# Attention, feed-forward and weight-split work moved from the Pool engine to the Vector engine

A Trainium2 kernel in Tile, reviewed for correctness before it was run.

## The reference

~~~python
import math
import jax, jax.numpy as jnp
from jax import lax
import numpy as np
D_MODEL = 1024
BATCH = 1
SEQ = 512
DEPTH = 2
GRID_W = 64
CTX_LEN = 256
N_Q_HEADS = 8
N_KV_HEADS = 2
GQA_GROUP = N_Q_HEADS // N_KV_HEADS
HEAD_DIM = 128
ATTN_WIDTH = N_Q_HEADS * HEAD_DIM
KV_WIDTH = N_KV_HEADS * HEAD_DIM
ROPE_THETA = 10000.0
ROPE_FREQS = HEAD_DIM // 4
Q_BLOCK = 128
ATTN_SCALE = 1.0 / math.sqrt(HEAD_DIM)
GMLP_WIDTH = D_MODEL
GMLP_GROUPS = 4
GMLP_GROUP_DIM = GMLP_WIDTH // GMLP_GROUPS
CHUNK = 128
CONV_WIDTH = D_MODEL
CONV_KERNEL = 31
CONV_PAD = CONV_KERNEL // 2
N_BRANCHES = 3
D_FF = 4 * D_MODEL
EPS = 1e-6
Q_OFF = 0
K_OFF = Q_OFF + ATTN_WIDTH
V_OFF = K_OFF + KV_WIDTH
GU_OFF = V_OFF + KV_WIDTH
GV_OFF = GU_OFF + GMLP_WIDTH
CG_OFF = GV_OFF + GMLP_WIDTH
GATE_OFF = CG_OFF + 2 * CONV_WIDTH
IN_COLS = GATE_OFF + N_BRANCHES * D_MODEL
kernel_name = 'hybrid_gqa_gmlp_conformer_dit_block'
def rms_norm(x, g):
    xf = x.astype(jnp.float32)
    y = xf * lax.rsqrt(jnp.mean(xf * xf, axis=-1, keepdims=True) + EPS)
    return (y * g.astype(jnp.float32)).astype(x.dtype)
def layer_norm(x, g, b):
    xf = x.astype(jnp.float32)
    mu = jnp.mean(xf, axis=-1, keepdims=True)
    var = jnp.mean(jnp.square(xf - mu), axis=-1, keepdims=True)
    y = (xf - mu) * lax.rsqrt(var + EPS)
    return (y * g.astype(jnp.float32) + b.astype(jnp.float32)).astype(x.dtype)
def modulate(h, shift, scale):
    return h * (1.0 + scale) + shift
def axial_rope_tables(n_rows):
    row = jnp.repeat(jnp.arange(n_rows), GRID_W).astype(jnp.float32)
    col = jnp.tile(jnp.arange(GRID_W), n_rows).astype(jnp.float32)
    inv = ROPE_THETA ** (-jnp.arange(ROPE_FREQS, dtype=jnp.float32) / ROPE_FREQS)
    ang = jnp.concatenate([row[:, None] * inv, col[:, None] * inv], axis=-1)
    return jnp.cos(ang), jnp.sin(ang)
def apply_rope(x, cos, sin):
    half = HEAD_DIM // 2
    x1, x2 = x[..., :half], x[..., half:]
    c = cos[None, :, None, :].astype(x.dtype)
    s = sin[None, :, None, :].astype(x.dtype)
    return jnp.concatenate([x1 * c - x2 * s, x2 * c + x1 * s], axis=-1)
def q_heads(p, q_norm_g):
    B, L, _ = p.shape
    return rms_norm(p[..., Q_OFF:K_OFF].reshape(B, L, N_Q_HEADS, HEAD_DIM), q_norm_g)
def kv_heads(pkv, k_norm_g):
    B, L, _ = pkv.shape
    k = rms_norm(pkv[..., :KV_WIDTH].reshape(B, L, N_KV_HEADS, HEAD_DIM), k_norm_g)
    v = pkv[..., KV_WIDTH:].reshape(B, L, N_KV_HEADS, HEAD_DIM)
    return k, v
def gqa_attend(q, k, v):
    s = jnp.einsum('bqhgd,bkhd->bhgqk', q, k).astype(jnp.float32) * ATTN_SCALE
    p = jax.nn.softmax(s, axis=-1).astype(v.dtype)
    return jnp.einsum('bhgqk,bkhd->bqhgd', p, v)
def latent_attention(q, k_all, v_all):
    B, S = q.shape[0], q.shape[1]
    nb = S // Q_BLOCK
    qb = q.reshape(B, nb, Q_BLOCK, N_KV_HEADS, GQA_GROUP, HEAD_DIM).transpose(1, 0, 2, 3, 4, 5)
    ob = lax.map(lambda qi: gqa_attend(qi, k_all, v_all), qb)
    return ob.transpose(1, 0, 2, 3, 4, 5).reshape(B, S, ATTN_WIDTH)
def chunk_spatial_gate(u, v, ws, bs):
    B, L, _ = v.shape
    nc = L // CHUNK
    vg = v.reshape(B, nc, CHUNK, GMLP_GROUPS, GMLP_GROUP_DIM)
    sv = jnp.einsum('gpq,bnqgc->bnpgc', ws, vg) + bs.T[None, None, :, :, None]
    return u * sv.reshape(B, L, GMLP_WIDTH)
def conformer_conv(a, conv_w, conv_b, norm_g, norm_b, w_o):
    gl = a[..., :CONV_WIDTH] * jax.nn.sigmoid(a[..., CONV_WIDTH:])
    y = lax.conv_general_dilated(gl, conv_w[:, None, :], window_strides=(1,),
                                 padding=[(CONV_PAD, CONV_PAD)],
                                 dimension_numbers=('NWC', 'WIO', 'NWC'),
                                 feature_group_count=CONV_WIDTH) + conv_b
    y = jax.nn.silu(layer_norm(y, norm_g, norm_b))
    return y @ w_o
def mixer_merge(p, attn, w_attn_o, gmlp_norm_g, gmlp_ws, gmlp_bs, w_gmlp_o,
                conv_w, conv_b, conv_norm_g, conv_norm_b, w_conv_o, w_out):
    a_out = attn @ w_attn_o
    gu = jax.nn.gelu(p[..., GU_OFF:GV_OFF])
    gv = rms_norm(jax.nn.gelu(p[..., GV_OFF:CG_OFF]), gmlp_norm_g)
    g_out = chunk_spatial_gate(gu, gv, gmlp_ws, gmlp_bs) @ w_gmlp_o
    c_out = conformer_conv(p[..., CG_OFF:GATE_OFF], conv_w, conv_b, conv_norm_g, conv_norm_b, w_conv_o)
    gates = jax.nn.sigmoid(p[..., GATE_OFF:])
    ga = gates[..., :D_MODEL]
    gg = gates[..., D_MODEL:2 * D_MODEL]
    gc = gates[..., 2 * D_MODEL:]
    return (ga * a_out + gg * g_out + gc * c_out) @ w_out
def sq_relu_mlp(h, w1, w2):
    return jnp.square(jax.nn.relu(h @ w1)) @ w2
def setup_inputs(seed: int = 0) -> dict:
    key = jax.random.key(seed)
    ks = jax.random.split(key, 32)
    f32 = jnp.float32
    def nrm(k, shape, scale):
        return jax.random.normal(k, shape, f32) * scale
    def gain(k, shape):
        return 1.0 + 0.1 * jax.random.normal(k, shape, f32)
    L = DEPTH
    return {
        'x': nrm(ks[0], (BATCH, SEQ, D_MODEL), 1.0),
        'c': nrm(ks[1], (BATCH, D_MODEL), 1.0),
        'ctx': nrm(ks[2], (BATCH, CTX_LEN, D_MODEL), 1.0),
        'c_ctx': nrm(ks[3], (D_MODEL,), 1.0),
        'ada_w': nrm(ks[4], (L, D_MODEL, 6 * D_MODEL), 0.5 * D_MODEL ** -0.5),
        'ada_b': nrm(ks[5], (L, 6 * D_MODEL), 0.02),
        'mix_pre_g': gain(ks[6], (L, D_MODEL)),
        'mix_post_g': gain(ks[7], (L, D_MODEL)),
        'w_in': nrm(ks[8], (L, D_MODEL, IN_COLS), D_MODEL ** -0.5),
        'q_norm_g': gain(ks[9], (L, HEAD_DIM)),
        'k_norm_g': gain(ks[10], (L, HEAD_DIM)),
        'w_attn_o': nrm(ks[11], (L, ATTN_WIDTH, D_MODEL), ATTN_WIDTH ** -0.5),
        'gmlp_norm_g': gain(ks[12], (L, GMLP_WIDTH)),
        'gmlp_ws': nrm(ks[13], (L, GMLP_GROUPS, CHUNK, CHUNK), CHUNK ** -0.5),
        'gmlp_bs': gain(ks[14], (L, GMLP_GROUPS, CHUNK)),
        'w_gmlp_o': nrm(ks[15], (L, GMLP_WIDTH, D_MODEL), GMLP_WIDTH ** -0.5),
        'conv_w': nrm(ks[16], (L, CONV_KERNEL, CONV_WIDTH), CONV_KERNEL ** -0.5),
        'conv_b': nrm(ks[17], (L, CONV_WIDTH), 0.02),
        'conv_norm_g': gain(ks[18], (L, CONV_WIDTH)),
        'conv_norm_b': nrm(ks[19], (L, CONV_WIDTH), 0.02),
        'w_conv_o': nrm(ks[20], (L, CONV_WIDTH, D_MODEL), CONV_WIDTH ** -0.5),
        'w_out': nrm(ks[21], (L, D_MODEL, D_MODEL), D_MODEL ** -0.5),
        'ffn_pre_g': gain(ks[22], (L, D_MODEL)),
        'ffn_post_g': gain(ks[23], (L, D_MODEL)),
        'w_ff1': nrm(ks[24], (L, D_MODEL, D_FF), D_MODEL ** -0.5),
        'w_ff2': nrm(ks[25], (L, D_FF, D_MODEL), D_FF ** -0.5),
    }
def reference(x, c, ctx, c_ctx, ada_w, ada_b, mix_pre_g, mix_post_g, w_in, q_norm_g, k_norm_g,
              w_attn_o, gmlp_norm_g, gmlp_ws, gmlp_bs, w_gmlp_o, conv_w, conv_b, conv_norm_g,
              conv_norm_b, w_conv_o, w_out, ffn_pre_g, ffn_post_g, w_ff1, w_ff2):
    B, S, _ = x.shape
    n_ctx = ctx.shape[1]
    ROWS = S // GRID_W
    cos, sin = axial_rope_tables(ROWS)
    xc = ctx
    for l in range(DEPTH):
        last = l == DEPTH - 1
        mod = (jax.nn.silu(c) @ ada_w[l] + ada_b[l])[:, None, :]
        sh1, sc1, g1, sh2, sc2, g2 = jnp.split(mod, 6, axis=-1)
        modc = jax.nn.silu(c_ctx) @ ada_w[l] + ada_b[l]
        shc1, scc1, gc1, shc2, scc2, gc2 = jnp.split(modc, 6, axis=-1)
        h = modulate(rms_norm(x, mix_pre_g[l]), sh1, sc1)
        hc = modulate(rms_norm(xc, mix_pre_g[l]), shc1, scc1)
        p = h @ w_in[l]
        q = apply_rope(q_heads(p, q_norm_g[l]), cos, sin)
        k, v = kv_heads(p[..., K_OFF:GU_OFF], k_norm_g[l])
        k = apply_rope(k, cos, sin)
        if last:
            kc, vc = kv_heads(hc @ w_in[l][:, K_OFF:GU_OFF], k_norm_g[l])
        else:
            pc = hc @ w_in[l]
            qc = q_heads(pc, q_norm_g[l])
            kc, vc = kv_heads(pc[..., K_OFF:GU_OFF], k_norm_g[l])
        k_all = jnp.concatenate([kc, k], axis=1)
        v_all = jnp.concatenate([vc, v], axis=1)
        attn = latent_attention(q.reshape(B, S, N_KV_HEADS, GQA_GROUP, HEAD_DIM), k_all, v_all)
        y = mixer_merge(p, attn, w_attn_o[l], gmlp_norm_g[l], gmlp_ws[l], gmlp_bs[l], w_gmlp_o[l],
                        conv_w[l], conv_b[l], conv_norm_g[l], conv_norm_b[l], w_conv_o[l], w_out[l])
        x = x + g1 * rms_norm(y, mix_post_g[l])
        h2 = modulate(rms_norm(x, ffn_pre_g[l]), sh2, sc2)
        x = x + g2 * rms_norm(sq_relu_mlp(h2, w_ff1[l], w_ff2[l]), ffn_post_g[l])
        if not last:
            attn_c = gqa_attend(qc.reshape(B, n_ctx, N_KV_HEADS, GQA_GROUP, HEAD_DIM), kc, vc)
            yc = mixer_merge(pc, attn_c.reshape(B, n_ctx, ATTN_WIDTH), w_attn_o[l], gmlp_norm_g[l],
                             gmlp_ws[l], gmlp_bs[l], w_gmlp_o[l], conv_w[l], conv_b[l],
                             conv_norm_g[l], conv_norm_b[l], w_conv_o[l], w_out[l])
            xc = xc + gc1 * rms_norm(yc, mix_post_g[l])
            hc2 = modulate(rms_norm(xc, ffn_pre_g[l]), shc2, scc2)
            xc = xc + gc2 * rms_norm(sq_relu_mlp(hc2, w_ff1[l], w_ff2[l]), ffn_post_g[l])
    return x
_drawn_inputs = setup_inputs
def setup_inputs(seed=0):
    import zlib
    import numpy as np
    out = dict(_drawn_inputs(seed))
    spreads = {}
    factors = {'ctx': 4.688, 'q_norm_g': 8.0, 'k_norm_g': 8.0, 'conv_b': 7.95, 'conv_norm_b': 8.0}
    for name, (base, spread) in spreads.items():
        noise = np.random.default_rng([zlib.crc32(name.encode()), seed]).standard_normal(out[name].shape)
        drawn = base * np.exp(spread * noise) if base else spread * noise
        out[name] = __import__('jax').numpy.asarray(drawn.astype(out[name].dtype))
    for name, factor in factors.items():
        out[name] = (out[name] * factor).astype(out[name].dtype)
    return out
~~~

## The kernel before

This version passed the check below.

Parts that the change does not touch are left out, as marked.

~~~python
import math
from contextlib import ExitStack, contextmanager
import numpy as np
import concourse.bass as bass
import concourse.tile as tile
from concourse import mybir
from concourse.masks import make_identity
from concourse._compat import with_exitstack
F32 = mybir.dt.float32
F32R = mybir.dt.float32r
I32 = mybir.dt.int32
BF16 = mybir.dt.bfloat16
AF = mybir.ActivationFunctionType
ALU = mybir.AluOpType
AX = mybir.AxisListType
P = 128
D = 1024
KB = D // P
SEQ = 512
CTX = 256
T0 = SEQ + CTX
DEPTH = 2
HD = 128
SCALE = 1.0 / math.sqrt(HD)
Q0, K0, V0, GU0, GV0, CA0, CB0, GATE0 = 0, 1024, 1280, 1536, 2560, 3584, 4608, 5632
TAPS = 31
PAD = 15
# ... lines 28 to 30 left out
GLU_EARLY = [0, 1]
GLU_BESIDE = [(1, 3, 5, 7), (1, 3, 5)]
GLU_LATE = [(0, 2), (0, 2)]
CONV_GATES = [(0, 5, 1), (1, 4, 1)]
MODS_STEPS = 2
UP_AHEAD = 6
JOINT_DOWN = [1, 0]
EPS = 1e-6
def _rope_constants():
    rows = SEQ // 64
    row = np.repeat(np.arange(rows), 64).astype(np.float32)
    col = np.tile(np.arange(64), rows).astype(np.float32)
# ... lines 43 to 46 left out
def trunk_kernel(ctx: ExitStack, tc: tile.TileContext, x, c, ctx_in, c_ctx, ada_w, ada_b, mix_pre_g, mix_post_g,
# ... lines 48 to 51 left out
    cst = ctx.enter_context(tc.tile_pool(name="cst", bufs=1))
    outer = ctx.enter_context(tc.tile_pool(name="outer", bufs=1))
    psp = ctx.enter_context(tc.tile_pool(name="psp", bufs=1, space=bass.MemoryType.PSUM))
    dram = ctx.enter_context(tc.tile_pool(name="dram", bufs=1, space=bass.MemoryType.DRAM))
# ... lines 56 to 59 left out
    def ps2():
        return psp.tile([P, 1024], F32, tag="ps", bufs=3, name=nm("ps"))
    half_banks = [None]
    def ps1():
        if half_banks[0] is None:
            return ps2()[:, 0:512]
        return half_banks[0].tile([P, 512], F32, tag="pq", bufs=2, name=nm("pq"))
# ... lines 67 to 69 left out
    def stage(name, raw=0, singles=True):
        with tc.tile_pool(name=nm(name), bufs=1) as pool, \
                tc.tile_pool(name=nm(name + "_b"), bufs=1, space=bass.MemoryType.PSUM) as banks:
# ... lines 73 to 79 left out
    def o_(shape, tag, bufs, dt=F32):
        return outer.tile(shape, dt, tag=tag, bufs=bufs, name=nm(tag))
    def t_(shape, tag, bufs, dt=F32):
        return stage_pool[0].tile(shape, dt, tag=tag, bufs=bufs, name=nm(tag))
    ident = cst.tile([P, P], F32, name="ident")
    make_identity(nc, ident)
    eps = cst.tile([P, 1], F32, name="eps")
    nc.gpsimd.memset(eps, EPS)
    by_act = [False]
    means = cst.tile([P, P], F32, name="means")
    nc.gpsimd.memset(means, 1.0 / D)
    pick = cst.tile([P, 2, 32], F32, name="pick")
# ... lines 92 to 94 left out
    ACT_E, DVE_E, SP_E = mybir.EngineType.Activation, mybir.EngineType.DVE, mybir.EngineType.SP
# ... lines 96 to 130 left out
    def raw_tile(shape):
# ... lines 132 to 135 left out
        return o_(shape, "wraw", 2)
    def wload(src, nk, ncols, pool_lo=False):
        raw = raw_tile([P, nk, ncols])
        nc.sync.dma_start(raw, src.rearrange("(k p) c -> p k c", p=P))
# ... lines 140 to 150 left out
    def gemm_t(ps, w, xs, T, c0=0, parts=None):
        whi, wlo = w
        nk = len(xs)
        for k in range(nk):
            xhi, xlo = xs[k]
            for j, (wt, xt) in enumerate(((whi, xhi), (whi, xlo), (wlo, xhi))):
                for s0, n, d0 in parts or segs(T):
                    nc.tensor.matmul(ps[:, d0:d0 + n], wt[:, k, c0:c0 + P], xt[:, s0:s0 + n],
                                     start=k == 0 and j == 0, stop=k == nk - 1 and j == 2)
    def gemm_n(o, tok0, ws, xs):
        wk = []
        for hi, lo in ws:
# ... lines 163 to 165 left out
        for k in range(nk):
            xhi, xlo = xs[k]
            whi, wlo = wk[k]
            for j, (xt, wt) in enumerate(((xhi, whi), (xhi, wlo), (xlo, whi))):
                nc.tensor.matmul(o, xt[:, tok0:tok0 + P], wt, start=k == 0 and j == 0, stop=k == nk - 1 and j == 2)
    def wload_n(src, pool_lo=False):
        return [wload(src[0:512], 4, 256, pool_lo), wload(src[512:1024], 4, 256, pool_lo)]
    def wload_kv(l, pool_lo, tiles=range(4)):
        return [wload(w_in[l][k * 256:(k + 1) * 256, K0:K0 + 512], 2, 512, pool_lo) for k in tiles]
    bg = []
# ... lines 176 to 193 left out
    c2 = cst.tile([P, KB, 32], F32, name="c2")
    for l in range(DEPTH):
        mods.append(cst.tile([P, 6, KB, 2], F32, name=f"mod{l}"))
        Gd.append(dram.tile([2, 2, D], F32, name=f"gd{l}"))
    cos_sb = cst.tile([P, 4, 64], F32, name="cos_sb")
    sin_sb = cst.tile([P, 4, 64], F32, name="sin_sb")
# ... lines 200 to 207 left out
    def parameters():
# ... lines 209 to 222 left out
        vec = cst.tile([P, 228], F32, name="vec")
# ... lines 224 to 231 left out
    def late_parameters():
# ... lines 233 to 238 left out
        for l, crows in enumerate(crs):
# ... lines 240 to 242 left out
            cw = cst.tile([P, TAPS * 8], F32, name=f"cw{l}")
# ... lines 244 to 329 left out
    HF = [2]
# ... lines 331 to 343 left out
    def pre_norm(X, xn, grp, l, which, hT):
# ... lines 345 to 349 left out
        s = slice(i0 * P, i0 * P + w)
        for kb in range(0, KB, 2):
            ps = ps1()
            views = [ps[:, w * q:w * q + w] for q in range(2)]
# ... lines 354 to 366 left out
    def gain_bcast(grp, l, which):
        Gb = t_([P, D], "Gb", 2)
        nc.scalar.dma_start(Gb, Gd[l][which, grp[2]:grp[2] + 1, :].to_broadcast([P, D]))
        return Gb
    def post_norm(X, Y, grp, ss, out=None, aside=False):
        i0, n, r = grp
        s1 = o_([P, 12], "ss", 4)[:, :n]
        nc.vector.tensor_reduce(s1, ss, axis=AX.X, op=ALU.add)
        rs = o_([P, 12], "rs", 4)[:, :n]
        rstd_by_act(rs, s1, n, D)
        for i in range(n):
            w = D if out is None else D // 2
            for c0 in range(0, D, w):
                s = slice(c0, c0 + w)
                xi, yi = X[i0 + i][:, s], Y[i0 + i][:, s]
                if aside:
                    nc.scalar.activation(yi, yi, AF.Copy, scale=rs[:, i:i + 1])
                    nc.gpsimd.tensor_tensor(xi, xi, yi, ALU.add)
                else:
                    nc.vector.scalar_tensor_tensor(xi, yi, rs[:, i:i + 1], xi, op0=ALU.mult, op1=ALU.add)
                if out is not None:
                    q = nc.scalar if c0 else nc.sync
                    q.dma_start(out[0, (i0 + i) * P:(i0 + i + 1) * P, s], xi)
    def hT_tiles(n, alloc, tag="hT"):
        return [(alloc([P, n], tag, 16, F32R), alloc([P, n], tag, 16, F32R)) for _ in range(KB)]
    def natural(src, xs, parts, joint, sink, after=None, pool_lo=False):
        def unit(u, some, after=None):
            ws = wload_n(src[:, u * 256:(u + 1) * 256], pool_lo and u > 2)
            for grp in some:
                i0, n, _ = grp
                ps = ps2()
                for i in range(n):
                    gemm_n(ps[:, i * 256:(i + 1) * 256], (i0 + i) * P, ws, xs)
                sink(grp, u, ps[:, :n * 256].rearrange("p (i c) -> p i c", c=256))
                if after is not None:
                    after(grp)
            pump(1)
        for u in range(joint):
            unit(u, [grp for part in parts for grp in part])
        for part in parts:
            for u in range(joint, 4):
                unit(u, part, after if u == 3 else None)
    def streamed(src, xs, ntok, sink, tick, pool_lo=False):
        for u in range(2):
            pss = [ps2() for _ in range(ntok // 2)]
            for kt in range(4):
                hi, lo = wload(src[kt * 256:(kt + 1) * 256, u * 512:(u + 1) * 512], 2, 512, pool_lo)
                for i in range(ntok):
                    o = pss[i // 2][:, (i % 2) * 512:(i % 2) * 512 + 512]
# ... lines 416 to 421 left out
                    if kt == 3 and i % 2 == 1:
                        sink((i - 1, 2, 0), u, pss[i // 2].rearrange("p (i c) -> p i c", c=512))
                tick(kt)
    def attention(l, hT, T, last, md, w_kv=None):
        NT = T // P
        def r_(shape, tag, bufs):
            return o_(shape, "hT", 16, F32R) if last else t_(shape, tag, bufs, F32R)
        W = w_in[l]
        vec = vecs[l]
        def rope_tabs(gsrc, tags, bufs):
            gb = t_([P, HD], "gb", 1)
            nc.scalar.dma_start(gb, gsrc[l:l + 1].to_broadcast([P, HD]))
            C = t_([P, 4, HD], tags[0], bufs)
            S = t_([P, 4, HD], tags[1], bufs)
            for i in range(4):
                nc.vector.tensor_tensor(C[:, i, 0:64], cos_sb[:, i, :], gb[:, 0:64], ALU.mult)
                nc.vector.tensor_tensor(C[:, i, 64:], cos_sb[:, i, :], gb[:, 64:], ALU.mult)
                nc.vector.scalar_tensor_tensor(S[:, i, 0:64], sin_sb[:, i, :], -1.0, gb[:, 64:], op0=ALU.mult, op1=ALU.mult)
                nc.vector.tensor_tensor(S[:, i, 64:], sin_sb[:, i, :], gb[:, 0:64], ALU.mult)
            return C, S
        def keys_values(ws):
            pss = [ps2() for _ in range(3)]
            for k in range(KB):
                xhi, xlo = hT[k]
                whi, wlo = (w[:, k % 2, :] for w in ws[k // 2])
                for i in range(6):
                    o = pss[i // 2][:, (i % 2) * 512:(i % 2) * 512 + 512]
                    tok = slice(i * P, (i + 1) * P)
                    for j, (xt, wt) in enumerate(((xhi, whi), (xhi, wlo), (xlo, whi))):
                        nc.tensor.matmul(o, xt[:, tok], wt, start=k == 0 and j == 0, stop=k == KB - 1 and j == 2)
            k_nat = t_([P, 6, 256], "PT", 4)
            for i, ps in enumerate(pss):
# ... lines 454 to 457 left out
            return k_nat
        def proj_nat(c0, sink):
            ws = wload_n(W[:, c0:c0 + 256])
            for i0, n in ((0, 4), (4, 2)):
                ps = ps2()
                for i in range(n):
                    gemm_n(ps[:, i * 256:(i + 1) * 256], (i0 + i) * P, ws, hT)
                sink(slice(i0, i0 + n), ps[:, :n * 256].rearrange("p (i c) -> p i c", c=256))
        def head_rstd(o, ntok):
            ss = t_([P, 12], "hss", 2)
            n = 2 * ntok
            for i in range(n):
                junk = t_([P, HD], "junkh", 1, BF16)
                nc.scalar.activation(junk, o[:, i // 2, (i % 2) * HD:(i % 2 + 1) * HD], AF.Square, accum_out=ss[:, i:i + 1])
            rs = t_([P, 12], "hrs", 3)
            rstd_of(rs[:, :n], ss[:, :n], n, HD)
            return rs
        def rope(o, C, S):
            ov = o[:, 0:4, :].rearrange("p i (h d) -> p i h d", h=2)
            for h in range(2):
                t2 = t_([P, 4, HD], "rt2", 1)
                nc.vector.tensor_tensor(t2[:, :, 0:64], ov[:, :, h, 64:], S[:, :, 0:64], ALU.mult)
                nc.vector.tensor_tensor(t2[:, :, 64:], ov[:, :, h, 0:64], S[:, :, 64:], ALU.mult)
                nc.gpsimd.tensor_tensor(ov[:, :, h, :], ov[:, :, h, :], C, ALU.mult)
                nc.vector.tensor_tensor(ov[:, :, h, :], ov[:, :, h, :], t2, ALU.add)
        def to_heads(o, h, g, ntok, tag, bufs):
            ps = ps2()
            for i in range(ntok):
                nc.tensor.transpose(ps[:, i * P:(i + 1) * P], o[:, i, h * HD:(h + 1) * HD], ident)
            hi = r_([P, ntok * P], tag, bufs)
            lo = r_([P, ntok * P], tag, bufs)
            nc.scalar.copy(hi[:, 0:512], ps[:, 0:512])
            nc.vector.tensor_tensor(lo[:, 0:512], ps[:, 0:512], hi[:, 0:512].bitcast(F32), ALU.subtract)
            if ntok > 4:
                nc.scalar.activation(hi[:, 512:768], ps[:, 512:768], AF.Copy, scale=g)
                nc.vector.scalar_tensor_tensor(lo[:, 512:768], ps[:, 512:768], g, hi[:, 512:768].bitcast(F32),
                                               op0=ALU.mult, op1=ALU.subtract)
            return hi, lo
        def q_stage(p, q):
            ws = wload_n(W[:, Q0 + 256 * p:Q0 + 256 * p + 256], True)
            o = t_([P, NT, 256], "pn", 1)
            for i0 in range(0, NT, 2):
                ps = ps1()
                for i in range(2):
                    gemm_n(ps[:, i * 256:(i + 1) * 256], (i0 + i) * P, ws, hT)
                    yield 2.6
                nc.scalar.copy(o[:, i0:i0 + 2, :], ps.rearrange("p (i c) -> p i c", c=256))
            rq = head_rstd(o, NT)
            sc = t_([P, 12], "sc", 2)
            nc.vector.tensor_scalar(sc[:, :2 * NT], rq[:, :2 * NT], SCALE, None, op0=ALU.mult)
            nsc = t_([P, 12], "nsc", 2)
            nc.vector.tensor_scalar(nsc[:, :2 * NT], rq[:, :2 * NT], -SCALE, None, op0=ALU.mult)
            rope(o, Cq, Sq)
            q[p] = (o, sc, nsc, p // 2)
        Ck, Sk = rope_tabs(k_norm_g, ("Pm", "Pm"), 3)
        Cq, Sq = rope_tabs(q_norm_g, ("C", "S"), 1)
        vhi = t_([P, 6, 256], "vhi", 1, F32R)
        vlo = t_([P, 6, 256], "vlo", 1, F32R)
        if w_kv is not None:
            k_nat = keys_values(w_kv)
        else:
            k_nat = t_([P, 6, 256], "PT", 4)
            proj_nat(K0, lambda s, ps: nc.scalar.copy(k_nat[:, s, :], ps))
        rs = head_rstd(k_nat, 6)
        for i in range(6):
            for h in range(2):
                t = k_nat[:, i, h * HD:(h + 1) * HD]
                nc.gpsimd.tensor_scalar(t, t, rs[:, 2 * i + h:2 * i + h + 1], 1.0, op0=ALU.mult, op1=ALU.mult)
        rope(k_nat, Ck, Sk)
        q = {}
        for _ in q_stage(0, q):
            pass
        if w_kv is None:
            proj_nat(V0, lambda s, ps: split(vhi[:, s, :], vlo[:, s, :], ps))
        kT = [to_heads(k_nat, h, vec["kg"], 6, "kT", 4) for h in range(2)]
        acc, spilled, spare = {}, {}, []
        def S_step(qT, qs, h, i):
            ctxq = i >= 4
            nkt = 2 if ctxq else 6
            key0 = 512 if ctxq else 0
# ... lines 538 to 541 left out
            for m, (a, b) in enumerate(((qhi, khi), (qhi, klo), (qlo, khi))):
                for s0, n in ((512, 256),) if ctxq else ((0, 512), (512, 256)):
                    nc.tensor.matmul(ps[:, s0 - key0:s0 - key0 + n], a[:, i * P:(i + 1) * P], b[:, s0:s0 + n],
                                     start=m == 0, stop=m == 2)
            nk = nkt * P
            mx = t_([P, 1], "mx", 4)
            nc.vector.tensor_reduce(mx, ps[:, :nk], axis=AX.X, op=ALU.max)
            col = 2 * i + h
            nb = t_([P, 1], "nb", 4)
            nc.vector.tensor_tensor(nb, mx, nsc[:, col:col + 1], ALU.mult)
            Pm = t_([P, T0], "Pm", 3)
            sm = t_([P, 1], "sm", 4)
            nc.scalar.activation(Pm[:, :nk], ps[:, :nk], AF.Exp, bias=nb, scale=sc[:, col:col + 1], accum_out=sm)
            rc = t_([P, 1], "rc", 4)
            nc.vector.reciprocal(rc, sm)
            nc.gpsimd.tensor_scalar(Pm[:, :nk], Pm[:, :nk], rc, 1.0, op0=ALU.mult, op1=ALU.mult)
            return Pm
        def T_step(Pm, PT, attn, kv, i):
            ctxq = i >= 4
            nkt = 2 if ctxq else 6
            PThi, PTlo = PT
            nk = nkt * P
            pt = ps2()
            for kt in range(nkt):
                nc.tensor.transpose(pt[:, kt * P:(kt + 1) * P], Pm[:, kt * P:(kt + 1) * P], ident)
            ptv = pt[:, :nk].rearrange("p (t q) -> p t q", q=P)
            s = slice((i % 2) * P, (i % 2 + 1) * P)
            nc.scalar.copy(PThi[:, :nkt, s], ptv)
            nc.vector.tensor_tensor(PTlo[:, :nkt, s], ptv, PThi[:, :nkt, s].bitcast(F32), ALU.subtract)
            if i % 2 == 1:
                po = ps1()
                kt0 = 4 if ctxq else 0
                vs = slice(kv * HD, (kv + 1) * HD)
                for kt in range(nkt):
                    for m, (a, b) in enumerate(((vhi, PThi), (vhi, PTlo), (vlo, PThi))):
                        nc.tensor.matmul(po[:, :256], a[:, kt0 + kt, vs], b[:, kt, :],
                                         start=kt == 0 and m == 0, stop=kt == nkt - 1 and m == 2)
                s = slice((i // 2) * 256, (i // 2) * 256 + 256)
                split(attn[0][:, s], attn[1][:, s], po[:, :256])
        parts = [(s0, n) for s0, n, _ in segs(T)]
        def attn_o(p, attn):
            for u in range(2):
                w = wload(w_attn_o[l, p * 256:(p + 1) * 256, u * 512:(u + 1) * 512], 2, 512, True)
                for cc in range(4):
                    cidx = u * 4 + cc
                    if p == 0:
                        acc[cidx] = t_([P, T], "acc", 8)
                    for s0, n in parts:
                        ps = ps1()
                        gemm_t(ps, w, attn, T, c0=cc * P, parts=[(s0, n, 0)])
                        a = acc[cidx][:, s0:s0 + n]
                        if p == 0:
                            nc.scalar.copy(a, ps[:, :n])
                        else:
                            nc.vector.tensor_tensor(a, a, ps[:, :n], ALU.add)
                        yield 6 * n / 2400
                    if p == 3 and cidx < g0:
                        if cidx in spilled:
                            sga[cidx] = t_([P, T], "Pm", 3)
                            nc.sync.dma_start(sga[cidx], spilled[cidx])
                        nc.scalar.activation(sga[cidx], sga[cidx], AF.Sigmoid)
                        gated(cidx)
        def gated(cidx):
            nc.gpsimd.tensor_tensor(acc[cidx], acc[cidx], sga[cidx], ALU.mult)
            nc.scalar.dma_start(md[cidx], acc[cidx])
        def gate_tile(p, cidx):
            if p == 0:
                return t_([P, T], "acc", 8)
            if p == 4:
                return t_([P, T], "Pm", 3)
            if p < 3:
                return t_([P, T], "sga", 2)
            if not spare:
                kind = gates_kept[0]
                gates_kept[0] += 1
                if kind == 0:
                    both = t_([P, NT, 256], "pn", 1).rearrange("p a b -> p (a b)")
                    spare.extend([both[:, 0:T], both[:, T:2 * T]])
                else:
                    spare.append(o_([P, T], "hT", 16) if last else t_([P, T], "qT", 4))
            return spare.pop(0)
        gates_kept = [0]
        def gate_a(p, cidx):
            off = GATE0 + cidx * P
            w = wload(W[:, off:off + P], KB, P, True)
            sg = gate_tile(p, cidx)
            for s0, n in parts:
                ps = ps1()
                gemm_t(ps, w, hT, T, parts=[(s0, n, 0)])
                nc.scalar.activation(sg[:, s0:s0 + n], ps[:, :n], AF.Copy if p < 4 else AF.Sigmoid)
                yield 24 * n / 2400
            if p == 0:
                spilled[cidx] = dram.tile([P, T], F32, name=nm("sgd"))
                nc.sync.dma_start(spilled[cidx], sg)
            else:
                sga[cidx] = sg
        sga = {}
        LOOK = 2
        AHEAD = 1
        qT, attn, PT, Pm = {}, {}, {}, {}
        ngate = GATES_1 if last else GATES_0
        cq = 2.6 * NT
# ... lines 644 to 661 left out
        for k in range(len(steps) + LOOK):
            if k < len(steps):
# ... lines 664 to 682 left out
                if h == 1 and i == NT - AHEAD and p < 3:
                    while p + 1 not in q:
                        fill(state["spent"] + 0.1)
                    qT[p + 1, 0] = to_heads(q[p + 1][0], 0, vec["qg"], NT, "qT", 4)
                Pm[k] = S_step(qT[p, h], q[p], h, i)
            if k >= LOOK:
                p, h, i = steps[k - LOOK]
                if i == 0:
                    attn[p, h] = (r_([P, T], "attn", 6), r_([P, T], "attn", 6))
                if i % 2 == 0:
                    PT = (t_([P, 6, 256], "PT", 4, F32R), t_([P, 6, 256], "PT", 4, F32R))
                T_step(Pm.pop(k - LOOK), PT, attn[p, h], p // 2, i)
                heads_done[0] += i == NT - 1
            if k < len(steps):
# ... lines 697 to 704 left out
        for _ in attn_o(3, [attn[3, 0], attn[3, 1]]):
            pass
        for cidx in range(g0, KB):
            for _ in gate_a(4, cidx):
                pass
            gated(cidx)
    def gate(l, b, cidx, hT, T, bufs, pool_lo=False, f=AF.Sigmoid):
        off = GATE0 + b * D + cidx * P
        w = wload(w_in[l][:, off:off + P], KB, P, pool_lo)
        ps = ps2()
        gemm_t(ps, w, hT, T)
# ... lines 716 to 718 left out
    def gmlp_conv(l, hT, T, last, md, yd, s1):
        NT = T // P
        NS = T // 256
        W = w_in[l]
        vec = vecs[l]
        def conv(cidx, G):
            y = spare_banks[0].tile([P, NS, 256], F32, tag="cy", bufs=1 if NS > 2 else 2, name=nm("cy"))
# ... lines 726 to 735 left out
            if cidx == 0:
                nc.gpsimd.tensor_copy(s1, yf)
            else:
                nc.gpsimd.tensor_tensor(s1, s1, yf, ALU.add)
            nc.scalar.dma_start(yd[cidx], yf)
            yield
        def glu(cidx):
            G = t_([P, NS, 256 + 2 * PAD], "G", 3)
            nc.gpsimd.memset(G[:, 0, 0:PAD], 0.0)
            nc.gpsimd.memset(G[:, 1, PAD + 256:], 0.0)
            if NS > 2:
                nc.gpsimd.memset(G[:, 2, 0:PAD], 0.0)
                nc.gpsimd.memset(G[:, 2, PAD + 256:], 0.0)
            w = wload(W[:, CB0 + cidx * P:CB0 + (cidx + 1) * P], KB, P, True)
            ps = ps2()
            gemm_t(ps, w, hT, T)
            sg = t_([P, T], "sg", 2)
            nc.scalar.activation(sg, ps[:, :T], AF.Sigmoid)
            w = wload(W[:, CA0 + cidx * P:CA0 + (cidx + 1) * P], KB, P, True)
            ps = ps2()
            gemm_t(ps, w, hT, T)
# ... lines 757 to 821 left out
        for cidx in range(KB):
            sg = gate(l, 1, cidx, hT, T, 2, pool_lo=True)
            w = wload(w_gmlp_o[l, :, cidx * P:(cidx + 1) * P], KB, P, True)
            ps = ps2()
            gemm_t(ps, w, gin, T)
            nc.vector.tensor_tensor(sg, ps[:, :T], sg, ALU.mult)
            mg = t_([P, T], "mg", 1)
            nc.scalar.dma_start(mg, md[cidx])
            nc.gpsimd.tensor_tensor(mg, mg, sg, ALU.add)
            nc.scalar.dma_start(md[cidx], mg)
            pump(10)
# ... lines 833 to 836 left out
    def conv_out(l, hT, T, last, md, yd, s1):
        NT = T // P
        vec = vecs[l]
        def across(col):
            ps = ps2()
            for i in range(NT):
                dg = t_([P, P], "dg", NT)
                nc.vector.tensor_scalar(dg, ident, col[:, i:i + 1], float(D), op0=ALU.mult, op1=ALU.mult)
                nc.tensor.matmul(ps[:, i * P:(i + 1) * P], means, dg, start=True, stop=True)
            b = t_([P, T], "bc", 1)
            nc.scalar.copy(b, ps[:, :T])
            return b
        ga, gb, gx = CONV_GATES[l]
        sgs = [gate(l, 2, cidx, hT, T, 8) for cidx in range(ga)]
        ps = ps2()
        for s0, n, _ in segs(T):
            nc.tensor.matmul(ps[:, s0:s0 + n], means, s1[:, s0:s0 + n], start=True, stop=True)
        mub = t_([P, T], "bc", 1)
        nc.scalar.copy(mub, ps[:, :T])
        for cidx in range(ga, gb):
            sgs.append(gate(l, 2, cidx, hT, T, 8))
            pump_mods(1)
        s2 = t_([P, T], "s2", 1)
        yc = []
        for cidx in range(KB):
            y = t_([P, T], "yr", 8)
            nc.sync.dma_start(y, yd[cidx])
# ... lines 864 to 872 left out
        for i in range(NT):
            nc.tensor.matmul(pm[:, i:i + 1], s2[:, i * P:(i + 1) * P], means[:, 0:1], start=True, stop=True)
        va = t_([P, 6], "va", 1)
        nc.vector.tensor_scalar(va[:, :NT], pm[:, :NT], EPS, None, op0=ALU.add)
        rl = t_([P, 6], "rl", 1)
        rsqrt(rl[:, :NT], va[:, :NT], NT)
        for cidx in range(gb, gb + gx):
            sgs.append(gate(l, 2, cidx, hT, T, 8, f=AF.Copy))
            pump_mods(1)
        rb = across(rl)
        for cidx in range(gb + gx, KB):
            sgs.append(gate(l, 2, cidx, hT, T, 8, f=AF.Copy))
            pump_mods(1)
        zs = []
        for cidx in range(KB):
            y = yc[cidx]
            nc.vector.tensor_tensor(y, y, rb, ALU.mult)
# ... lines 890 to 894 left out
        with here(ACT_E):
            for sg in sgs[gb:]:
                nc.scalar.activation(sg, sg, AF.Sigmoid)
        mh = []
        for cidx in range(KB):
            w = wload(w_conv_o[l, :, cidx * P:(cidx + 1) * P], KB, P)
            ps = ps2()
            gemm_t(ps, w, zs, T)
# ... lines 903 to 909 left out
            split(hi, lo, mg)
            mh.append((hi, lo))
            pump_mods(1)
        pump_mods(64)
        return mh
    xd = dram.tile([4, P, D], F32, name="xd")
    LAT, CTXG = (0, 4, 0), (4, 2, 1)
# ... lines 917 to 923 left out
    with stage("start", 6):
        conditioning()
        X = [t_([P, D], "X", 6) for _ in range(6)]
# ... lines 927 to 930 left out
        def x_columns(grp):
            normed(X, xn, grp)
            w = grp[1] * P
            per = 1024 // w
            for kb in range(0, KB, per):
                ps = ps2()
                for q in range(per):
# ... lines 938 to 947 left out
            i0, n, r = grp
            s = slice(i0 * P, (i0 + n) * P)
            t = xT[grp, k]
            m = mods[0]
            nc.vector.tensor_scalar(t, t, m[:, 1, k, r:r + 1], m[:, 0, k, r:r + 1], op0=ALU.mult, op1=ALU.add)
            split(hT[k][0][:, s], hT[k][1][:, s], t)
        for i in range(6):
            x_load(0, X[i:i + 1], i, nc.sync)
            for _ in range(2):
                next(small, None)
        for _ in small:
            pass
        w_kv = wload_kv(0, True, (0, 1))
        ada = [ada_shift_scale(j) for j in range(4)]
        next(ada[0])
        x_columns(LAT)
        w_kv += wload_kv(0, True, (2, 3))
        x_columns(CTXG)
        for j in range(4):
            if j < 3:
                next(ada[j + 1])
            next(ada[j])
            for grp in (LAT, CTXG):
                for k in (2 * j, 2 * j + 1):
                    modulated(grp, k)
        late_parameters()
    for l in range(DEPTH):
        last = l == DEPTH - 1
        groups = [(0, 2, 0), (2, 2, 0)] if last else [(0, 2, 0), (2, 2, 0), CTXG]
        T = SEQ if last else T0
        NT = T // P
        md = dram.tile([KB, P, T], F32, name=f"md{l}")
        yd = dram.tile([KB, P, T], F32, name=f"yd{l}")
        with stage("attn"):
            attention(l, hT, T, last, md, None if l else w_kv)
        with tc.tile_pool(name=nm("s1p"), bufs=1) as s1p:
            s1 = s1p.tile([P, T], F32, name=nm("s1"))
            if l == 0:
                def side(tag, bufs):
                    return lambda: s1p.tile([P, 512], F32, tag=tag, bufs=bufs, name=nm(tag))
                for v in (2, 3, 4):
                    mods_bg.append(ada_sums(0, v, 2, side("araw", 2), side("asum", 2), 512, side("aprod", 1)))
            with stage("gmlp", singles=False):
                gmlp_conv(l, hT, T, last, md, yd, s1)
            with stage("conv"):
                mh = conv_out(l, hT, T, last, md, yd, s1)
        if l == 0:
            setB = ctx.enter_context(tc.tile_pool(name="setB", bufs=1))
            def b_(shape, tag, bufs, dt=F32):
                return setB.tile(shape, dt, tag="hB", bufs=16, name=nm("hB"))
        with stage("ffn", 4 if last else 2):
            X = [t_([P, D], "X", NT) for _ in range(NT)]
            Y = [t_([P, D], "Y", NT) for _ in range(NT)]
            h2 = hT_tiles(T, b_)
            HF[0] = 4
            gb, ssq = {}, {}
            fine = [[(0, 2, 0)], [(2, 1, 0), (3, 1, 0)]] if last else [[g] for g in groups]
            def prepare(which, some):
                gb.clear()
                for g in some:
                    ssq[g] = t_([P, g[1], 4], "ssq", 3)
                    if g[2] not in gb:
                        gb[g[2]] = gain_bcast(g, l, which)
            def squares(grp, u, y):
                for i in range(grp[1]):
                    junk = t_([P, 256], "junk", 2, BF16)
                    nc.scalar.activation(junk, y(i), AF.Square, accum_out=ssq[grp][:, i, u:u + 1])
            def sink(grp, u, ps):
                if grp == groups[0] and u == 2:
                    with here(SP_E):
                        x_load(l, X, 0, nc.sync)
                s = slice(u * 256, (u + 1) * 256)
                squares(grp, u, lambda i: ps[:, i, :])
                for i in range(grp[1]):
                    nc.vector.tensor_tensor(Y[grp[0] + i][:, s], ps[:, i, :], gb[grp[2]][:, s], ALU.mult)
            def after(g):
                post_norm(X, Y, g, ssq[g])
                pre_norm(X, Y, g, l, 1, h2)
            prepare(0, groups)
            by_act[0] = True
            with here(ACT_E):
                root = o_([P, 12], "rsq", 2)
                nc.scalar.activation(root[:, 0:1], eps, AF.Sqrt)
            natural(w_out[l], mh, [[g] for g in groups], 1, sink, after, True)
            Y = [t_([P, D], "Y", NT) for _ in range(NT)]
            for ch in range(4):
                fs = [(o_([P, T], "hT", 16, F32R), o_([P, T], "hT", 16, F32R)) for _ in range(8)]
                def up(j, w, s0, n):
                    ps = ps2()
                    gemm_t(ps, w, h2, T, parts=None if n == T else [(s0, n, 0)])
                    f = t_([P, T], "ff", 2)
                    nc.scalar.activation(f[:, :n], ps[:, :n], AF.Relu)
                    nc.gpsimd.tensor_tensor(f[:, :n], f[:, :n], f[:, :n], ALU.mult)
                    hi, lo = fs[j]
                    split(hi[:, s0:s0 + n], lo[:, s0:s0 + n], f[:, :n])
                def w_up(j):
                    col = ch * 1024 + j * P
                    return wload(w_ff1[l, :, col:col + P], KB, P, ch == 0)
                rest = range(8)
                if ch == 0:
                    held = {}
                    cut = groups[-1][0] * P
                    na = UP_AHEAD
                    for j in range(na):
                        held[j] = w_up(j)
                        up(j, held[j], 0, cut)
                        pump(1)
                    for j in range(na):
                        j = (j + max(na - 4, 0)) % na
                        up(j, held[j] if j >= na - 4 else w_up(j), cut, T - cut)
                        pump(1)
                    rest = range(na, 8)
                for j in rest:
                    up(j, w_up(j), 0, T)
                    if not last and (ch, j) == (1, 0):
                        for m, v in [(0, 5)] + [(1, v) for v in range(6)]:
                            bg.append(ada_sums(m, v, 1 if m and v > 1 else 2, lambda: raw_tile([P, D]), lambda: t_([P, D], "Gb", 2)))
                    pump(2)
                def sink2(grp, u, ps):
                    for i in range(grp[1]):
                        w = ps.shape[2]
                        y = Y[grp[0] + i][:, u * w:(u + 1) * w]
                        if ch == 0:
                            nc.scalar.copy(y, ps[:, i, :])
                        else:
                            nc.vector.tensor_tensor(y, y, ps[:, i, :], ALU.add)
                    if ch == 3:
                        s = slice(u * 256, (u + 1) * 256)
                        squares(grp, u, lambda i: Y[grp[0] + i][:, s])
                        for i in range(grp[1]):
                            nc.gpsimd.tensor_tensor(Y[grp[0] + i][:, s], Y[grp[0] + i][:, s], gb[grp[2]][:, s], ALU.mult)
                def after2(g):
                    post_norm(X, Y, g, ssq[g], out if last else None, last and g[0] == 2)
                    if not last:
                        for i in range(g[0], min(4, g[0] + g[1])):
                            nc.sync.dma_start(xd[i], X[i])
                    if not last:
                        pre_norm(X, Y, g, l + 1, 0, hT)
                f_src = w_ff2[l, ch * 1024:(ch + 1) * 1024]
                if ch < 3:
                    streamed(f_src, fs, NT, sink2, lambda kt: pump(1))
                else:
                    drain()
                    prepare(1, [g for part in fine for g in part])
                    if not last:
                        hT = hT_tiles(T0, b_)
                    natural(f_src, fs, fine, JOINT_DOWN[l], sink2, after2)
_INS = ["x", "c", "ctx", "c_ctx", "ada_w", "ada_b", "mix_pre_g", "mix_post_g", "w_in", "q_norm_g", "k_norm_g",
        "w_attn_o", "gmlp_norm_g", "gmlp_ws", "gmlp_bs", "w_gmlp_o", "conv_w", "conv_b", "conv_norm_g",
        "conv_norm_b", "w_conv_o", "w_out", "ffn_pre_g", "ffn_post_g", "w_ff1", "w_ff2"]
def kernel(**inputs):
    import concourse.bacc as _bacc
    import concourse.tile as _tile
    from concourse.bass_utils import run_bass_kernel_spmd as _run
    nc = _bacc.Bacc("TRN2", target_bir_lowering=False, num_devices=1, dynamic_dma_scratch_size=256)
    arrays, args = {}, []
    given = {n: np.ascontiguousarray(np.asarray(inputs[n])) for n in _INS}
    given["rope_cos"], given["rope_sin"] = _rope_constants()
    for name, a in given.items():
        arrays[f"in_{name}_dram"] = a
        args.append(nc.dram_tensor(f"in_{name}_dram", a.shape, mybir.dt.from_np(a.dtype), kind="ExternalInput").ap())
    args.append(nc.dram_tensor("out_0_dram", (1, SEQ, D), F32, kind="ExternalOutput").ap())
# ... lines 1110 to 1113 left out
TC_ARGS = dict(schedule_with_timeline_sim=True)
~~~

## The change

The version takes most elementwise work in the attention and feed-forward stages off GpSimd and gives it to VectorE. This covers the rope product, the key scaling, the softmax normalisation, the gated product, the squared ReLU and the post-norm gain. The low halves of the split weights follow, by dropping the `pool_lo` argument at those call sites. The squared ReLU now multiplies the PSUM value by its ReLU, since VectorE can read PSUM, so the arithmetic should stay as it was.

~~~diff
--- before.py
+++ after.py
@@ -477,9 +477,9 @@
             for h in range(2):
                 t2 = t_([P, 4, HD], "rt2", 1)
                 nc.vector.tensor_tensor(t2[:, :, 0:64], ov[:, :, h, 64:], S[:, :, 0:64], ALU.mult)
                 nc.vector.tensor_tensor(t2[:, :, 64:], ov[:, :, h, 0:64], S[:, :, 64:], ALU.mult)
-                nc.gpsimd.tensor_tensor(ov[:, :, h, :], ov[:, :, h, :], C, ALU.mult)
+                nc.vector.tensor_tensor(ov[:, :, h, :], ov[:, :, h, :], C, ALU.mult)
                 nc.vector.tensor_tensor(ov[:, :, h, :], ov[:, :, h, :], t2, ALU.add)
         def to_heads(o, h, g, ntok, tag, bufs):
             ps = ps2()
             for i in range(ntok):
@@ -493,9 +493,9 @@
                 nc.vector.scalar_tensor_tensor(lo[:, 512:768], ps[:, 512:768], g, hi[:, 512:768].bitcast(F32),
                                                op0=ALU.mult, op1=ALU.subtract)
             return hi, lo
         def q_stage(p, q):
-            ws = wload_n(W[:, Q0 + 256 * p:Q0 + 256 * p + 256], True)
+            ws = wload_n(W[:, Q0 + 256 * p:Q0 + 256 * p + 256])
             o = t_([P, NT, 256], "pn", 1)
             for i0 in range(0, NT, 2):
                 ps = ps1()
                 for i in range(2):
@@ -521,9 +521,9 @@
         rs = head_rstd(k_nat, 6)
         for i in range(6):
             for h in range(2):
                 t = k_nat[:, i, h * HD:(h + 1) * HD]
-                nc.gpsimd.tensor_scalar(t, t, rs[:, 2 * i + h:2 * i + h + 1], 1.0, op0=ALU.mult, op1=ALU.mult)
+                nc.vector.tensor_scalar(t, t, rs[:, 2 * i + h:2 * i + h + 1], None, op0=ALU.mult)
         rope(k_nat, Ck, Sk)
         q = {}
         for _ in q_stage(0, q):
             pass
@@ -553,9 +553,9 @@
             sm = t_([P, 1], "sm", 4)
             nc.scalar.activation(Pm[:, :nk], ps[:, :nk], AF.Exp, bias=nb, scale=sc[:, col:col + 1], accum_out=sm)
             rc = t_([P, 1], "rc", 4)
             nc.vector.reciprocal(rc, sm)
-            nc.gpsimd.tensor_scalar(Pm[:, :nk], Pm[:, :nk], rc, 1.0, op0=ALU.mult, op1=ALU.mult)
+            nc.vector.tensor_scalar(Pm[:, :nk], Pm[:, :nk], rc, None, op0=ALU.mult)
             return Pm
         def T_step(Pm, PT, attn, kv, i):
             ctxq = i >= 4
             nkt = 2 if ctxq else 6
@@ -580,9 +580,9 @@
                 split(attn[0][:, s], attn[1][:, s], po[:, :256])
         parts = [(s0, n) for s0, n, _ in segs(T)]
         def attn_o(p, attn):
             for u in range(2):
-                w = wload(w_attn_o[l, p * 256:(p + 1) * 256, u * 512:(u + 1) * 512], 2, 512, True)
+                w = wload(w_attn_o[l, p * 256:(p + 1) * 256, u * 512:(u + 1) * 512], 2, 512)
                 for cc in range(4):
                     cidx = u * 4 + cc
                     if p == 0:
                         acc[cidx] = t_([P, T], "acc", 8)
@@ -601,9 +601,9 @@
                             nc.sync.dma_start(sga[cidx], spilled[cidx])
                         nc.scalar.activation(sga[cidx], sga[cidx], AF.Sigmoid)
                         gated(cidx)
         def gated(cidx):
-            nc.gpsimd.tensor_tensor(acc[cidx], acc[cidx], sga[cidx], ALU.mult)
+            nc.vector.tensor_tensor(acc[cidx], acc[cidx], sga[cidx], ALU.mult)
             nc.scalar.dma_start(md[cidx], acc[cidx])
         def gate_tile(p, cidx):
             if p == 0:
                 return t_([P, T], "acc", 8)
@@ -622,9 +622,9 @@
             return spare.pop(0)
         gates_kept = [0]
         def gate_a(p, cidx):
             off = GATE0 + cidx * P
-            w = wload(W[:, off:off + P], KB, P, True)
+            w = wload(W[:, off:off + P], KB, P)
             sg = gate_tile(p, cidx)
             for s0, n in parts:
                 ps = ps1()
                 gemm_t(ps, w, hT, T, parts=[(s0, n, 0)])
@@ -956,13 +956,13 @@
             for _ in range(2):
                 next(small, None)
         for _ in small:
             pass
-        w_kv = wload_kv(0, True, (0, 1))
+        w_kv = wload_kv(0, False, (0, 1))
         ada = [ada_shift_scale(j) for j in range(4)]
         next(ada[0])
         x_columns(LAT)
-        w_kv += wload_kv(0, True, (2, 3))
+        w_kv += wload_kv(0, False, (2, 3))
         x_columns(CTXG)
         for j in range(4):
             if j < 3:
                 next(ada[j + 1])
@@ -1027,23 +1027,23 @@
             by_act[0] = True
             with here(ACT_E):
                 root = o_([P, 12], "rsq", 2)
                 nc.scalar.activation(root[:, 0:1], eps, AF.Sqrt)
-            natural(w_out[l], mh, [[g] for g in groups], 1, sink, after, True)
+            natural(w_out[l], mh, [[g] for g in groups], 1, sink, after)
             Y = [t_([P, D], "Y", NT) for _ in range(NT)]
             for ch in range(4):
                 fs = [(o_([P, T], "hT", 16, F32R), o_([P, T], "hT", 16, F32R)) for _ in range(8)]
                 def up(j, w, s0, n):
                     ps = ps2()
                     gemm_t(ps, w, h2, T, parts=None if n == T else [(s0, n, 0)])
                     f = t_([P, T], "ff", 2)
                     nc.scalar.activation(f[:, :n], ps[:, :n], AF.Relu)
-                    nc.gpsimd.tensor_tensor(f[:, :n], f[:, :n], f[:, :n], ALU.mult)
+                    nc.vector.tensor_tensor(f[:, :n], ps[:, :n], f[:, :n], ALU.mult)
                     hi, lo = fs[j]
                     split(hi[:, s0:s0 + n], lo[:, s0:s0 + n], f[:, :n])
                 def w_up(j):
                     col = ch * 1024 + j * P
-                    return wload(w_ff1[l, :, col:col + P], KB, P, ch == 0)
+                    return wload(w_ff1[l, :, col:col + P], KB, P)
                 rest = range(8)
                 if ch == 0:
                     held = {}
                     cut = groups[-1][0] * P
@@ -1074,9 +1074,9 @@
                     if ch == 3:
                         s = slice(u * 256, (u + 1) * 256)
                         squares(grp, u, lambda i: Y[grp[0] + i][:, s])
                         for i in range(grp[1]):
-                            nc.gpsimd.tensor_tensor(Y[grp[0] + i][:, s], Y[grp[0] + i][:, s], gb[grp[2]][:, s], ALU.mult)
+                            nc.vector.tensor_tensor(Y[grp[0] + i][:, s], Y[grp[0] + i][:, s], gb[grp[2]][:, s], ALU.mult)
                 def after2(g):
                     post_norm(X, Y, g, ssq[g], out if last else None, last and g[0] == 2)
                     if not last:
                         for i in range(g[0], min(4, g[0] + g[1])):
~~~

## The check

The check is the build for the chip, then a run in the instruction-level simulator with its race detector on. The run must end, and the outputs must be finite and agree with the reference within bounds. The ways it can end:

A. it passes
B. a data race: two accesses to the same memory (SBUF, PSUM or DRAM) that nothing orders, a PSUM bank conflict among them
C. a semaphore race: a wait that different increments can meet, or an increment or clear that is not ordered with a wait and can change what the wait sees
D. deadlock or hang: instructions wait on each other for ever, whether the build finds the cycle, the simulator stops, or the run times out
E. NaN or inf turns up in an output or on the way
F. wrong values: finite, but they differ from the reference by more than the check allows
G. a read of memory that was never written or still holds another tile's data, or an access out of bounds
H. the build refuses the kernel: no space, an operand or instruction that the hardware rules do not allow, or a check of the builder such as low-precision accumulation
I. the chip stops the program with an error

## The review, before the run

**Squared ReLU, the only changed expression.** The new line is `nc.vector.tensor_tensor(f[:, :n], ps[:, :n], f[:, :n], ALU.mult)`.
- For x > 0 both forms give x·x in fp32. For x ≤ 0 the result is a signed zero, which `split` carries harmlessly.
- Only one input is in PSUM, which respects the PSUM page's limit of one PSUM tensor input per VectorE instruction.
- The read may span 768 fp32, or 3072 bytes and two banks. The kept line `nc.vector.tensor_tensor(sg, ps[:, :T], sg, ALU.mult)` already has that form and width.
- ScalarE and VectorE now both read this `ps`. The multiply consumes the `f` that the ReLU wrote, so the two reads are ordered by data and cannot meet in a bank.
- `f[:, :n]` is fully written before it is read, including the cut calls where n is `cut` or `T - cut`.

**PSUM slots.** `ps` in `up` is now held until the multiply rather than until the ReLU. Tag "ps" has 3 slots of two banks.
- In code order the GEMM, ReLU, multiply and split all precede the next `ps2()`, so each call needs one live slot.
- The earliest unscheduled instruction can therefore always get its slot. The longer hold costs overlap and closes no cycle.

**SBUF slots.** No `tile()` call visible in the change alters its shape, tag or `bufs`.
- "Pm" 3, "PT" 4, "acc" 8, "ff" 2, "rt2" 1 and "wraw" 2 are requested in the same code order.
- The background generators advance on constants such as `yield 2.6` and `6 * n / 2400`. Emission order does not depend on the engine.

**Weight split.** The body of `wload` after the load is partly hidden.
- Its other branch already runs in the version that passed. It serves `proj_nat`, the units with `u <= 2` in `natural`, the `w_ff1` loads for `ch > 0`, and `w_conv_o`.
- Those uses cover the [P, 4, 256] and [P, 8, 128] shapes. `streamed` covers [P, 2, 512] with its default `pool_lo=False`.
- The "start" stage takes that branch for the first time at `wload_kv(0, False, (0, 1))`. A hidden dependence on the stage is the one thing that cannot be read here.
- Positional arguments still line up. `natural(..., sink, after)` leaves `pool_lo` at its default, and `wload_kv` takes False second.

**In-place VectorE operations.** The scalings of `t` and `Pm` write exactly the bytes they read. The two-port hazard concerns partially shifted overlap, so an identical range is safe. The rope product on `ov[:, :, h, :]` has the same in-place form as the add after it.

**Order inside rope.** `t2` is read from the unmodified halves of `ov` before the product overwrites them. All four operations now share one engine, and Tile's tracked dependencies still supply the waits. The second head reuses the single "rt2" slot only after the first head's add.

**Builder rules.**
- `tensor_scalar(..., None, op0=ALU.mult)` already builds on VectorE with immediates. The [P, 1] pointer scalar is used on VectorE in `across`. Combining them is ordinary, and the dropped `op1` multiplied by 1.0.
- Every two-input SBUF operation shown starts at partition 0, so the quadrant hang rule does not apply.
- No accumulation dtype changes.

**Softmax normalisation.** `rc` comes from VectorE and `Pm` from ScalarE. The scaled `Pm` goes to TensorE transposes and is freed after `T_step`. Three slots for `LOOK = 2` fit as before, and the values are the same fp32 product.

**Post-norm gain.** `squares` reads Y on ScalarE before the in-place VectorE multiply. That write-after-read crosses engines, as it did with GpSimd, and Tile tracks it. `gb` is looked up at call time after `prepare(1, ...)`.

**Gated product.** The `md[cidx]` store reads `acc[cidx]` after the VectorE write, so it depends on that write through the tile.

**Least trusted place.** The hidden end of `wload`, as reached from the "start" stage, deserves the least trust. A new schedule under a busier VectorE comes next, since `schedule_with_timeline_sim=True` will reorder work. Neither gives a concrete failure.

Chances: A 93%, B 1%, C 0.5%, D 2%, E 0.5%, F 1%, G 0.5%, H 1%, I 0.5%.

Forecast: A

## The result

The version passed the check. It also gave the right result on a Trainium2 chip.

## An earlier try

An earlier version of this change was refused by the build:

~~~text
AssertionError: scalar_tensor_tensor: in0 and in1 cannot both be in PSUM; an instruction reads at most one non-scalar input from PSUM (copy one to SBUF first)
  line 1110, in kernel: trunk_kernel(tc, *args)
  line 1052, in trunk_kernel: up(j, held[j], 0, cut)
  line 1039, in up: nc.vector.scalar_tensor_tensor(f[:, :n], ps[:, :n], 0.0, ps[:, :n], op0=ALU.max, op1=ALU.mult)
~~~

From that version to this one:

~~~diff
--- before.py
+++ after.py
@@ -1030,19 +1030,20 @@
                 nc.scalar.activation(root[:, 0:1], eps, AF.Sqrt)
             natural(w_out[l], mh, [[g] for g in groups], 1, sink, after)
             Y = [t_([P, D], "Y", NT) for _ in range(NT)]
             for ch in range(4):
                 fs = [(o_([P, T], "hT", 16, F32R), o_([P, T], "hT", 16, F32R)) for _ in range(8)]
                 def up(j, w, s0, n):
                     ps = ps2()
                     gemm_t(ps, w, h2, T, parts=None if n == T else [(s0, n, 0)])
                     f = t_([P, T], "ff", 2)
-                    nc.vector.scalar_tensor_tensor(f[:, :n], ps[:, :n], 0.0, ps[:, :n], op0=ALU.max, op1=ALU.mult)
+                    nc.scalar.activation(f[:, :n], ps[:, :n], AF.Relu)
+                    nc.vector.tensor_tensor(f[:, :n], ps[:, :n], f[:, :n], ALU.mult)
                     hi, lo = fs[j]
                     split(hi[:, s0:s0 + n], lo[:, s0:s0 + n], f[:, :n])
                 def w_up(j):
                     col = ch * 1024 + j * P
                     return wload(w_ff1[l, :, col:col + P], KB, P)
                 rest = range(8)
                 if ch == 0:
                     held = {}
                     cut = groups[-1][0] * P
~~~

## Which parts matter

Each of these was run through the same check:

- the change without its part at lines 481 to 497 (from `nc.gpsimd.tensor_tensor(ov[:, :, h, :], ov[:, :, h, :], C, ALU.mult)`) of the kernel before: passed the check
- the change without its part at lines 525 to 557 (from `nc.gpsimd.tensor_scalar(t, t, rs[:, 2 * i + h:2 * i + h + 1], 1.0, op0`) of the kernel before: passed the check
- the change without its part at lines 584 to 605 (from `w = wload(w_attn_o[l, p * 256:(p + 1) * 256, u * 512:(u + 1) * 512], 2`) of the kernel before: passed the check

## Why

The change moves elementwise products from GpSimd to VectorE and drops `pool_lo` at several call sites. Only the squared ReLU gets a new operand. The whole version passed the check and was right on the chip.

**Squared ReLU.** The earlier try shows the slip that mattered. It passed `ps[:, :n]` as both tensor inputs of one `scalar_tensor_tensor`, and the build refused it: "in0 and in1 cannot both be in PSUM".
- This version keeps `nc.scalar.activation(f[:, :n], ps[:, :n], AF.Relu)`. It then runs `nc.vector.tensor_tensor(f[:, :n], ps[:, :n], f[:, :n], ALU.mult)`, with one input in PSUM and one in SBUF.
- For positive x it computes x·x. For other x, one factor is the ReLU's zero, so the product is zero.
- By the Trainium skill's page "PSUM — Partial Sum Buffer", the chip reads a second PSUM tensor input as zeros and reports nothing. By that rule the earlier form, if nothing had refused it, would have given wrong values on the chip with no error (not run).
- Both engines read `ps`. The multiply needs the `f` that the ReLU writes, so the ReLU's read comes first by data. Reading `ps` on VectorE without that dependence would have left only Tile's bank tracking between the two reads.

**PSUM slots.** `ps` now stays live until the multiply. Tag "ps" has `bufs=3`, and in `up` the multiply and split come in code order before the next call of `up`. The longer hold may cost overlap, but `up` itself waits for no later tile. The build and the run ended, so no deadlock over slots arose.

**Rope.** Both `t2` products read `ov` before the in-place product with `C` replaces it. The code order is unchanged, and Tile derives the waits from it. Had the product been moved above the `t2` lines, `t2` would hold values already multiplied by `C`: finite but wrong (not run).

**Post-norm gain.** `squares(grp, u, lambda i: Y[grp[0] + i][:, s])` stands before the in-place multiply by `gb`. With the two swapped, the sum of squares would include the gain and the normalisation would be wrong (not run).

**Scalings of keys and softmax.** `op0=ALU.mult` with None replaces a second multiply by 1.0, so the product is the same. Source and destination are the same range, so no shifted overlap arises.

**Weight split.** The end of `wload` is left out above. The branch without `pool_lo` was already in use, for instance in `w_up` when `ch > 0`. The passing run covers the new call sites, the "start" stage included.

**Parts left out.** Three versions passed, each with one part restored:
- the rope product together with the weights of `q_stage`;
- the key scaling together with the softmax scaling;
- the weights of `attn_o` together with `gated`.

None of these parts is needed for the check to pass, and the race detector found nothing in those mixtures of engines. The other parts (`gate_a`, the "start" loads, `natural`, `up`, `w_up`, the gain) were not left out one at a time.

The evidence does not settle whether the outputs match the earlier version bit for bit, nor whether the change is faster.

## On a chip

The result note says this version was right on a Trainium2 chip, so correctness there does not rest on the simulator alone. Speed stays open: the Trainium skill's page "SBUF — State Buffer" says VectorE instructions in a two-port mode contend with GpSimd, and those with two SBUF inputs contend with GpSimd instructions that read SBUF, and no time is shown for either version.

## The review in hindsight

The forecast of A was right. The deciding step was "Only one input is in PSUM", joined with the point that the multiply consumes the ReLU's output and so orders the two PSUM reads. The earlier try was refused on exactly the first of these rules.

At least two statements went further than the lines shown. "which `split` carries harmlessly" rests on a function whose body is left out. "Emission order does not depend on the engine" rests on the visible yields, while much of the code that consumes them is left out. Both fit the passing runs.

The end of `wload` as reached from the "start" stage was fairly marked as unreadable and did no harm.

## What to carry to other kernels

When work moves from GpSimd to VectorE, PSUM becomes a legal source, so check that each instruction takes at most one tensor input from it. The build refused the form with two.

When a second engine starts to read a PSUM tile, find what orders the two reads (a data dependence that Tile turns into a wait, Tile's bank tracking, or an explicit semaphore), and recount the slots with the tile's longer life. For in-place products, check that every reader of the old value still comes first in code order.
